# A change to a kernel

A Trainium2 kernel in raw Bass. Each change is traced through the code before it is run; then its result is given, and at the end why.

## The inputs

From the reference program:

~~~python
D_MODEL = 1024
BATCH = 1
SEQ = 256
DEPTH = 2
HEAD_DIM_ATTN = 64
N_HEADS_SB = 8
N_HEADS_DIL = 8
WIDTH_SB = N_HEADS_SB * HEAD_DIM_ATTN
WIDTH_DIL = N_HEADS_DIL * HEAD_DIM_ATTN
ATTN_WIDTH = WIDTH_SB + WIDTH_DIL
DIL_CONFIGS = ((128, 1), (512, 4), (2048, 16))
Q_BLOCK = 128
NUM_BUCKETS = 32
MAX_DISTANCE = 2048
N_HEADS_MLSTM = 8
HEAD_DIM_MLSTM = D_MODEL // N_HEADS_MLSTM
MLSTM_WIDTH = N_HEADS_MLSTM * HEAD_DIM_MLSTM
MLSTM_CHUNK = 128
CONV_WIDTH = 4
FORGET_BIAS_LO = 3.0
FORGET_BIAS_HI = 6.0
D_FF = 2816
N_EVEN = (DEPTH + 1) // 2
N_ODD = DEPTH // 2
EPS = 1e-6
N_EVEN_2 = (DEPTH + 1) // 2
N_ODD_2 = DEPTH // 2
HEAD_DIM = 64
NEG = -1e30
BIG = 1e30
NORM_EPS = 1e-6
N_BUCKETS = 32
MAX_DISTANCE_2 = 1024
N_BIAS_HEADS = 8
NSA_HEADS = 8
NSA_KV_HEADS = 2
NSA_GROUP = NSA_HEADS // NSA_KV_HEADS
CMP_LEN = 32
CMP_STRIDE = 16
CMP_HIDDEN = 256
SLC_BLOCK = 64
SLC_TOPN = 16
NSA_WINDOW = 512
NSA_QBLOCK = 128
MOBA_HEADS = 8
MOBA_BLOCK = 256
MOBA_TOPK = 3
MLA_HEADS = 4
def setup_inputs(seed=0):
    out = dict(first_inputs(seed))
    for name, value in second_inputs(seed + 1).items():
        if name != "x":
            out[name + "_2"] = value
    return out
def setup_inputs(seed=0):
    import zlib
    import numpy as np
    out = dict(_drawn_inputs(seed))
    spreads = {}
    factors = {'mlstm_head_g': 3.473,
     'rel_table_2': 3.129,
     'final_norm_2': 8.362,
     'norm_mix_2': 8.0,
     'norm_ffn_2': 3.498,
     'nsa_pos_k_2': 8.0,
     'nsa_pos_v_2': 8.0,
     'nsa_ck_w1_2': 4.53,
     'nsa_ck_w2_2': 5.074,
     'mla_q_norm_2': 8.0,
     'mla_kv_norm_2': 8.0,
     'mla_w_q_up_2': 3.111,
     'swa_sinks_2': 46.57}
    for name, (base, spread) in spreads.items():
        noise = np.random.default_rng([zlib.crc32(name.encode()), seed]).standard_normal(out[name].shape)
        drawn = base * np.exp(spread * noise) if base else spread * noise
        out[name] = jnp.asarray(drawn.astype(out[name].dtype))
    for name, factor in factors.items():
        out[name] = (out[name] * factor).astype(out[name].dtype)
    return out
~~~

## The kernel

This version passes the check below. Parts that the changes do not touch are left out, as marked.

~~~python
import math
from contextlib import ExitStack
import numpy as np
import concourse.bass as bass
from concourse import mybir
F32 = mybir.dt.float32
F32R = mybir.dt.float32r
ALU = mybir.AluOpType
ACT = mybir.ActivationFunctionType
AX = mybir.AxisListType
P = 128
T = 256
# ... lines 13 to 27 left out
PARTS = 3
LOOP = 6
GAINBUFS = 4
SLOT = 2048
# ... lines 32 to 87 left out
def build(nc, I, out):
    ctx = ExitStack()
    with ctx:
# ... lines 91 to 112 left out
        rw_high = sb("router_high", [P, P], F32R)
        rw_low = sb("router_low", [P, P], F32R)
        stat = sb("stat", [P, 8])
        psum = ctx.enter_context(nc.psum_tensor("psum", [P, 8, 512], F32))
        wh = [sb(f"wh{i}", [P, SLOT], F32R) for i in range(PARTS - 1)]
        wl = [sb(f"wl{i}", [P, SLOT], F32R) for i in range(PARTS - 1)]
        wh.append(nc.alloc_sbuf_tensor_at("wh2", [P, SLOT], F32R, offset=wide_addr))
# ... lines 120 to 124 left out
        piece_used = sem("piece_used")
        freed = sem("slot_freed")
        high = sem("high")
# ... lines 128 to 193 left out
        def moe_chunk(which, layer, c, i):
            e = c // EC if i is None else i + c // EC
# ... lines 196 to 206 left out
        def parts(n, shape):
            k, w = shape
            return [b[n % PARTS][:, 0:k * w].rearrange("p (k w) -> p k w", k=k) for b in (wh, wl)]
# ... lines 210 to 312 left out
        PADDED = [name for name in SOFT if SOFT[name]["pad"] is not None]
        at, steps = 0, 0
        for spec in SOFT.values():
            spec["head0"], spec["step0"], spec["steps"] = at, steps, 3 if spec["pad"] is None else 5
            at, steps = at + spec["heads"], steps + spec["heads"] * spec["steps"]
        STAGES = []
        stream = []
        def add(name, *args, gains=0, pieces=()):
            STAGES.append((name, args, gains))
# ... lines 322 to 326 left out
        for layer in range(2):
# ... lines 328 to 331 left out
            add("ffn", FC, False, pieces=[("ffn", (layer, 0), FC)])
# ... lines 333 to 347 left out
            add("ffn", FC, False, pieces=[("ffn", (layer, 1), FC)])
            add("residual", "norm", 0.5, gains=1)
        for layer in range(2):
# ... lines 351 to 370 left out
            add("ffn", E * EC, True, pieces=[("moe", (layer, 0), E * EC)])
# ... lines 372 to 374 left out
        for name, _, _ in STAGES:
# ... lines 376 to 385 left out
        assert len(GAINS) == sum(s[2] for s in STAGES)
# ... lines 387 to 390 left out
        JOINED = [s > 0 and (name, STAGES[s - 1][0]) in (("norm", "residual"), ("final", "residual"),
                                                         ("turn", "norm"), ("soft", "soft"), ("ffn", "router"),
                                                         ("ffn", "setup"),
                                                         ("residual", "ffn"), ("residual", "outproj"))
                  for s, (name, _, _) in enumerate(STAGES)] + [False]
        CROSSED = [3 * (s - sum(JOINED[1:s + 1])) for s in range(len(STAGES) + 1)]
# ... lines 397 to 402 left out
        def _(sp):
            def load(n, src, shape, i=None):
                if i is not None:
                    sp.wait_ge(freed, i * LOOP + (n - RING + 1))
                elif n >= RING:
# ... lines 408 to 427 left out
            for kind, what, more in stream:
# ... lines 429 to 431 left out
                elif kind == "ffn":
                    chunked(n, lambda which, c, i: ffn_chunk(which, *what, c if i is None else i * 2 + c), more)
# ... lines 434 to 438 left out
        def _(pool):
# ... lines 440 to 502 left out
            for s, (name, args, used) in enumerate(STAGES):
# ... lines 504 to 529 left out
                if name == "ffn" and INSTANCE[s] in ADA_TURNS:
# ... lines 531 to 537 left out
                for _ in range(used):
# ... lines 539 to 544 left out
        for name, args, _ in STAGES:
            PIECE0.append(n_piece)
            SQ0.append(n_sq)
            n_piece += (3 * args[0] if name == "ffn" else len(PROJ[args[0]]) if name == "project"
                        else SLOTS.get(name, 0))
            n_sq += 2 if name in ("norm", "final") or (name == "residual" and args[0] == "norm") else 0
        SPLIT0 = [PIECE0[s] - sum(SLOTS.get(n, 0) for n, _, _ in STAGES[:s] if n != "outproj")
                  for s in range(len(STAGES))]
        SPREAD0 = [sum(a[0] in ("ada", "gate") for n, a, _ in STAGES[:s] if n in ("norm", "residual"))
                   for s in range(len(STAGES))]
        def early(s):
            if s < len(STAGES) and STAGES[s][0] == "outproj":
                return [GU] * max(0, 2 - PIECE0[s] % PARTS)
            if s >= len(STAGES) or STAGES[s][0] not in ("ffn", "project"):
                return []
            if STAGES[s][0] == "ffn":
                return [GU] * (3 if STAGES[s][1][1] else 2)
            return [(KT, n) for n in WIDTHS[STAGES[s][1][0]][0:2]]
        def early_lows(s):
            return 1 if STAGES[s - 1][0] == "turn" else len(early(s))
        def ran(s, *names):
            return sum(n in names for n, _, _ in STAGES[:s])
        def wait_tile(eng, s, t):
            if t == 0:
                eng.wait_ge(tile_done, ran(s, "residual") + 1)
            else:
                eng.wait_ge(piece_used, PIECE0[s])
        def k_gate(s):
            return sum(n == "residual" and a[0] == "gate" for n, a, _ in STAGES[:s])
        GAIN0 = [sum(u for _, _, u in STAGES[:s]) for s in range(len(STAGES))]
        EXTRA = {"setup": 7 * 16, "mlstm": 10 * 16, "even": 16 * 16, "odd": 18 * 16}
        def ffn_bases(k):
            if k < 4:
                return k * FC, 3 * k * FC
            return 4 * FC + (k - 4) * E * EC, 12 * FC + 4 * (k - 4) * E * EC
        def wait_gain(eng, g):
            eng.wait_ge(gain_in[g % GAINBUFS], 16 * (g // GAINBUFS + 1))
        GB, UB = 4, 6
        route = big[:, 4096:8192]
        routing = big[:, 0:4096].rearrange("p (e t) -> p e t", e=E)
        cv = wide_flat[:, 0:4096].rearrange("p (m t) -> p m t", t=T)
        mE = [wide_flat[:, 4096 + W3 * i:4096 + W3 * (i + 1)] for i in range(2)]
        raw = big[:, 0:TT * H * VW].rearrange("p (t h w) -> p t h w", t=TT, h=H)
        hid = nrm[:, :, :].rearrange("p t (h w) -> p t h w", h=H)
        qm = big[:, O_QM:O_QM + 1536].rearrange("p (t h w) -> p t h w", t=TT, h=MH)
        blocksF = [big[:, N_F + 480 * i:N_F + 480 * (i + 1)].rearrange("p (j v n) -> p j v n", j=16, v=2)
                   for i in range(2)]
        cS = wide_flat[:, 0:256].rearrange("p (h t n) -> p h t n", h=H, t=TT)
        cPT = wide_flat[:, 1024:3072]
        cqT = wide_flat[:, 0:3 * T].rearrange("p (k t) -> p k t", t=T)
        @block.tensor
        def _(pe):
            def mm(out_, lhsT, rhs, start, stop, **kw):
                return pe.matmul(out_, lhsT, rhs, start=start, stop=stop, **kw)
            def piece_in(n, i=None):
                if i is None:
                    pe.wait_ge(loaded[n % RING], slot_count(n))
                else:
                    pe.wait_ge(loaded[n % RING], i * (16 * LOOP // RING) + slot_count(n))
            def used(last, n, i=None):
                last.then_inc(piece_used, 1)
                pe.wait_ge(piece_used, n + 1 if i is None else i * LOOP + (n + 1))
                pe.nop().then_inc(freed, 1)
            def split_in(n, i=None):
                pe.wait_ge(freed, n + 1 if i is None else i * LOOP + (n + 1))
            def three(out_, stationary, moving, first, last):
                (sh, sl), (mh, ml) = stationary, moving
                mm(out_, sh, mh, first, False)
                mm(out_, sh, ml, False, False)
                return mm(out_, sl, mh, False, last)
            def both(ap, *index):
                return [a[index] for a in ap]
            xs = (xh, xl)
            def setup(s, k):
                pe.wait_ge(extra_in, EXTRA["setup"])
                pe.transpose(psum[:, 0, 0:8], aux[0:8, 16:144], ident[0:8, 0:8])
                mm(psum[0:8, 1, 0:W3], aux[0:32, 0:8], big[0:32, 0:W3], True, True)
                mm(psum[0:8, 2, 0:W3], aux[0:32, 8:16], big[0:32, R_REL:R_REL + W3], True, True)
                mm(psum[0:8, 3, :], aux[0:32, 8:16], big[0:32, R_PAD:R_PAD + 512], True, True).then_inc(setup_pe, 1)
            def turn_pads():
                pe.wait_ge(setup_dve, 3)
                for i in range(2):
                    for t in range(TT):
                        lo, at = 383 - P * t, 32 * i + 8 * t
                        pe.transpose(psum[:, 4, at:at + 8], pad_m[i][:, lo + 1:lo + 1 + P], ident[0:8, 0:8])
                        last = pe.transpose(psum[:, 4, at + 16:at + 24], pad_b[i][:, lo:lo + P], ident[0:8, 0:8])
                last.then_inc(setup_pe, 1)
            def flip_pads():
# ... lines 633 to 638 stand in the diff
                    if JOINED[s] and half == 0:
                        pe.wait_ge(normed, 2 * ran(s, "norm") - 2 + t + 1)
                    for i in range(4):
# ... lines 642 to 647 stand in the diff
                steps = 4 if moe else 3
                def gate_up_products(c, i=None):
                    if c >= 2:
                        v = h0 + steps * (c - 1)
                        pe.wait_ge(hidden, v if i is None else i * (2 * steps) + v)
                    for which, bank in (("g", GB + c % 2), ("u", UB + c % 2)):
                        n = chunk_piece(n0, which, c, chunks)
                        split_in(n, i)
                        w = parts(n, GU)
                        for f in range(2):
                            for kt in range(KT):
                                last = three(psum[:, bank, f * T:(f + 1) * T],
                                             both(w, slice(0, P), kt, slice(f * P, (f + 1) * P)),
                                             both(xs, slice(0, P), kt, slice(0, T)), kt == 0, kt == KT - 1)
                        last.then_inc(piece_used, 1)
                def down_products(c, i=None):
                    v = h0 + steps * (c + 1)
                    pe.wait_ge(hidden, v if i is None else i * (2 * steps) + v)
                    n = chunk_piece(n0, "d", c, chunks)
                    split_in(n, i)
                    w, h = parts(n, DN), (hh[c % 2], hl[c % 2])
                    def product(f, t, half):
                        return three(psum[:, 2 * t + half, :],
                                     both(h, slice(0, P), f, slice(t * P, (t + 1) * P)),
                                     both(w, slice(0, P), f, slice(half * 512, (half + 1) * 512)),
                                     c == 0 and f == 0, c == chunks - 1 and f == 1)
                    if c < chunks - 1:
                        for f in range(2):
                            for t in range(TT):
                                for half in range(2):
                                    last = product(f, t, half)
                        last.then_inc(piece_used, 1)
                    else:
                        for t in range(TT):
                            for half in range(2):
                                for f in range(2):
                                    last = product(f, t, half)
                            last.then_inc(tile_done if t == 0 else piece_used, 1)
                gate_up_products(0)
                gate_up_products(1)
                if moe:
                    spread_routing(k - 4)
                down_products(0)
                with pe.Fori(0, loop_pairs(chunks)) as i:
                    for c in (1, 2):
                        gate_up_products(c + 1, i)
                        down_products(c, i)
                for c in range(1 + 2 * loop_pairs(chunks), chunks):
                    if c + 1 < chunks:
                        gate_up_products(c + 1)
                    down_products(c)
            def project(s, k, name):
                widths = WIDTHS[name]
                for j, pieces in enumerate(PROJ[name]):
                    n = PIECE0[s] + j
                    if j >= 4:
                        pe.wait_ge(proj_read, PROJ_AT[name] + j - 3)
                    split_in(n)
                    w = parts(n, (KT, widths[j]))
                    at = 0
                    for kind, c, m, _, _ in pieces:
                        for t in range(TT if kind in ("N", "V") else m // P):
                            for kt in range(KT):
                                if kind in ("N", "V"):
                                    width, a, b = m, both(xs, slice(0, P), kt, slice(t * P, (t + 1) * P)), \
                                        both(w, slice(0, P), kt, slice(c, c + m))
                                else:
                                    width, b, a = T, both(xs, slice(0, P), kt, slice(0, T)), \
                                        both(w, slice(0, P), kt, slice(c + t * P, c + (t + 1) * P))
                                last = three(psum[:, j % 4, at:at + width], a, b, kt == 0, kt == KT - 1)
                            at += width
                    last.then_inc(piece_used, 1)
            def outproj(s, k):
                for j in range(4):
                    n = PIECE0[s] + j
                    split_in(n)
                    w = parts(n, GU)
                    for t in range(TT):
                        for kt in range(KT):
                            last = three(psum[:, 2 * t + j // 2, (j % 2) * 256:(j % 2 + 1) * 256],
# ... lines 728 to 732 left out
            def stick(s, k):
                def scores(h):
# ... lines 735 to 738 left out
                    mm(psum[:, h % 2, 0:T], key[:, 0:P], q, True, True)
                    mm(psum[:, h % 2, T:W3], key[:, P:T], q[:, P:T], True, True).then_inc(stick_pe, 1)
                def later(h):
# ... lines 742 to 745 left out
                    mm(psum[:, b, 0:T], const[:, C_AFTER:C_AFTER + P], sp_h[:, 0:T], True, False,
                       skip_group_check=True)
                    mm(psum[:, b, P:T], const[:, C_ONES:C_ONES + P], sp_h[:, T:W3], False, True,
                       skip_group_check=True)
                    mm(psum[:, b, T:W3], const[:, C_AFTER:C_AFTER + P], sp_h[:, T:W3], True, True)\
                        .then_inc(stick_pe, 1)
                def values(h):
# ... lines 753 to 755 left out
                    mm(psum[:, 4, 64 * h:64 * h + 64], w[:, 0:P], v[:, 0], True, True)
                    mm(psum[:, 5, 64 * h:64 * h + 64], w[:, P:T], v[:, 0], True, False)
                    return mm(psum[:, 5, 64 * h:64 * h + 64], w[:, T:W3], v[:, 1], False, True)
# ... lines 759 to 765 left out
            def soft_attention(s, k, name):
                a = SOFT[name]
                h0, s0, n, dv = a["head0"], a["step0"], a["steps"], a["dv"]
                def scores(h):
                    if h >= 2:
                        pe.wait_ge(biased, s0 + n * (h - 2) + 1)
                    elif JOINED[s]:
                        pe.wait_ge(biased, s0)
                    parts = a["parts"](h)
                    for lo, hi, t in ((0, P, 0), (P, W3, 1)):
                        for i, (q, key) in enumerate(parts):
                            last = mm(psum[:, h % 2, lo:hi], q[:, t * P:(t + 1) * P], key[:, 0:hi - lo],
                                      i == 0, i == len(parts) - 1)
                    last.then_inc(score, 1)
                def turn_probs(h):
                    pe.wait_ge(expd, 2 * (h0 + h + 1))
                    if h >= 2 or JOINED[s]:
                        pe.wait_ge(p_read, h0 + h - 1)
                    for i in range(3):
                        last = pe.transpose(psum[:, 2 + h % 2, i * P:(i + 1) * P],
                                            wide[:, 0, h, i * P:(i + 1) * P], ident)
                    last.then_inc(p_turned, 1)
                def values(h):
                    pe.wait_ge(p_read, h0 + h + 1)
                    if JOINED[s] and h == 0:
                        pe.wait_ge(scaled, 2 * ran(s, "soft"))
                    p, c = PT[h % 2], slice(h * dv, (h + 1) * dv)
                    mm(psum[:, 4, c], p[:, 0:P], a["v"](h, 0), True, True)
                    mm(psum[:, 5, c], p[:, P:T], a["v"](h, 0), True, False)
                    mm(psum[:, 5, c], p[:, T:W3], a["v"](h, 1), False, True).then_inc(headout, 1)
                scores(0)
                scores(1)
                for h in range(a["heads"]):
                    turn_probs(h)
                    if h + 2 < a["heads"]:
                        scores(h + 2)
                    if h >= 1:
                        values(h - 1)
                values(a["heads"] - 1)
            def gates(s, k):
                pe.wait_ge(extra_in, EXTRA["mlstm"])
                pe.transpose(psum[:, 0, 0:64], aux[0:64, 16:144], ident[0:64, 0:64])
                for t in range(TT):
                    for i in range(2):
                        at = S_MG + 16 * t + 8 * i
                        last = pe.transpose(psum[0:8, 2 + i, t * P:(t + 1) * P], small[:, at:at + 8], ident)
                last.then_inc(gates_pe, 1)
                pe.wait_ge(gates_act, 2)
                for t in range(TT):
                    pe.transpose(psum[:, 1, 8 * t:8 * t + 8], aux[0:8, A_G + t * P:A_G + (t + 1) * P], ident[0:8, 0:8])
                    last = pe.transpose(psum[:, 1, 16 + 8 * t:24 + 8 * t],
                                        aux[0:8, A_F + t * P:A_F + (t + 1) * P], ident[0:8, 0:8])
                last.then_inc(gates_pe, 1)
            def mlstm(s, k):
                def products(h):
                    if h >= 2:
                        pe.wait_ge(ml_dve, 4 * (h - 1))
                    mm(psum[:, h % 2, 0:T], spread(ident[0:8, h], 1, P), aux[0:8, A_L:A_L + T], True, True)\
                        .then_inc(ml_pe, 1)
                    mm(psum[:, 2 + h % 2, 0:T], cv[:, 8 + h, 0:P], cv[:, h, :], True, True)
                    mm(psum[:, 2 + h % 2, T:W3], cv[:, 8 + h, P:T], cv[:, h, P:T], True, True).then_inc(ml_pe, 1)
                def values(h):
                    pe.wait_ge(ml_dve, 4 * (h + 1))
                    if h >= 2:
                        pe.wait_ge(ml_act, 2 * h - 1)
                    p, b = PT[h % 2], 4 + h % 2
                    mm(psum[:, b, 0:VW], p[:, 0:P], vM[:, 0, h, :], True, True)
                    mm(psum[:, b, VW:2 * VW], p[:, P:T], vM[:, 0, h, :], True, False)
                    mm(psum[:, b, VW:2 * VW], p[:, T:W3], vM[:, 1, h, :], False, True).then_inc(ml_pe, 1)
                products(0)
                for h in range(H):
                    if h + 1 < H:
                        products(h + 1)
                    values(h)
            def spread_vector(g, bank):
                wait_gain(pe, g)
                for half in range(2):
                    last = mm(psum[:, bank + half, :], const[:, C_ONES:C_ONES + P],
                              gain[g % GAINBUFS][:, half * 512:(half + 1) * 512], True, True)
                return last
            def norm(s, k, m):
                if m is not None:
                    if k_gate(s):
                        pe.wait_ge(gate_copied, k_gate(s))
                    spread_vector(GAIN0[s] + 1, 4)
                    spread_vector(GAIN0[s] + 2, 6).then_inc(spread_pe, 1)
                elif k == 1:
                    flip_pads()
            def residual(s, k, kind, coef):
                if k == 0:
# ... lines 856 to 861 stand in the diff
                pe.transpose(psum[:, 0, 32:64], aux[0:32, P:2 * P], ident[0:32, 0:32]).then_inc(comp_pe, 1)
                pe.wait_ge(comp_dve, 9)
                for i in range(2):
                    for half in range(2):
                        n = PIECE0[s] + 2 * i + half
                        piece_in(n)
                        w = slot(n, GU)
                        for kt in range(KT):
                            j = half * KT + kt
                            last = mm(psum[0:30, 1 + i, 0:256], blocksF[i][:, j, :, :], w[:, kt, :],
                                      j == 0, j == 15)
                        used(last, n)
                pe.wait_ge(comp_act, 1)
                for i in range(2):
                    for half in range(2):
                        at = N_U + 256 * i + P * half
                        last = pe.transpose(psum[:, 3, (2 * i + half) * 30:(2 * i + half + 1) * 30],
                                            big[0:30, at:at + P], ident[0:30, 0:30])
                last.then_inc(comp_pe, 1)
                pe.wait_ge(comp_dve, 10)
                for v in range(2):
                    for half in range(2):
                        g = N_GT + 30 * half + NCMP * v
                        mm(psum[64 * v:64 * v + 64, 4, 0:NCMP], aux[:, 256 + 64 * half:320 + 64 * half],
                           big[:, g:g + NCMP], half == 0, half == 1)
                for v in range(2):
                    for half in range(2):
                        g = N_GT + 60 + 30 * half + NCMP * v
                        last = mm(psum[0:NCMP, 5, 64 * v:64 * v + 64], big[:, g:g + NCMP],
                                  aux[:, 384 + 64 * half:448 + 64 * half], half == 0, half == 1)
                last.then_inc(comp_pe, 1)
            def cmp_attention(s, k):
                for h in range(H):
                    p0, c = 64 * (h // 4), N_Q + (h % 4) * T
                    for t in range(TT):
                        at = (2 * h + t) * 16
                        last = mm(psum[:, (0, 7)[h // 4], at:at + NCMP], big[p0:p0 + 64, c + t * P:c + (t + 1) * P],
                                  big[p0:p0 + 64, N_KCMP:N_KCMP + NCMP], True, True)
                last.then_inc(cmp_pe, 1)
                pe.wait_ge(cmp_act, 2)
                for i in range(2 * H):
                    last = pe.transpose(psum[0:NCMP, 1 + i // 4, (i % 4) * P:(i % 4 + 1) * P],
                                        cS[:, i // 2, i % 2, 0:NCMP], ident)
                last.then_inc(cmp_pe, 1)
                pe.wait_ge(cmp_act, 3)
                for h in range(H):
                    for t in range(TT):
                        i = 2 * h + t
                        v = N_VCMP + 64 * (h // 4)
                        last = mm(psum[:, 5 + t, 64 * h:64 * h + 64], cPT[0:NCMP, i * P:(i + 1) * P],
                                  big[0:NCMP, v:v + 64], True, True)
                last.then_inc(cmp_pe, 1)
            def latent(s, k):
                pe.wait_ge(lat_dve, 1)
                for t in range(TT):
                    for i in range(2):
                        pe.transpose(psum[:, 0, i * T + t * P:i * T + (t + 1) * P],
                                     big_n(O_CQ, 256)[:, t, i * P:(i + 1) * P], ident)
                    last = pe.transpose(psum[:, 1, t * P:(t + 1) * P], big_n(O_CKV, P)[:, t, :], ident)
                last.then_inc(lat_pe, 1)
                pe.wait_ge(lat_dve, 2)
                n = PIECE0[s]
                piece_in(n)
                w = slot(n, (2, 768))
                for t in range(TT):
                    for lo, hi in ((0, 512), (512, 768)):
                        for i in range(2):
                            last = mm(psum[:, 2 + 2 * t + lo // 512, 0:hi - lo], cqT[:, i, t * P:(t + 1) * P],
                                      w[:, i, lo:hi], i == 0, i == 1)
                used(last, n)
                piece_in(n + 1)
                w = slot(n + 1, (1, 1024))
                for t in range(TT):
                    for half in range(2):
                        last = mm(psum[:, (6, 0)[t] + half, :], cqT[:, 2, t * P:(t + 1) * P],
                                  w[:, 0, half * 512:(half + 1) * 512], True, True)
                used(last, n + 1)
                pe.wait_ge(lat_act, 3)
                pe.wait_ge(lat_dve, 3)
                for h in range(MH):
# ... lines 942 to 949 left out
            def router(s, k):
                for t in range(TT):
                    for kt in range(KT):
                        last = three(psum[:, 0, E * t:E * t + E], both(xs, slice(0, P), kt, slice(t * P, (t + 1) * P)),
                                     both((rw_high, rw_low), slice(0, P), slice(E * kt, E * kt + E)),
                                     kt == 0, kt == KT - 1)
                last.then_inc(route_pe, 1)
            def spread_routing(k):
# ... lines 958 to 961 left out
                for j in range(2):
# ... lines 963 to 965 left out
                    for e in range(E // 2):
                        last = mm(psum[:, e // 2, (e % 2) * T:(e % 2 + 1) * T],
                                  spread(ident[0:E, e + j * E // 2], 1, P), route[0:E, 1024:1024 + T], True, True)
                    last.then_inc(route_pe, 1)
            fns = {"setup": setup, "turn": turn, "ffn": ffn, "project": project, "outproj": outproj,
# ... lines 971 to 974 left out
            for s, (name, args, _) in enumerate(STAGES):
# ... lines 976 to 979 left out
        def _(act):
# ... lines 981 to 985 left out
            def high_part(n, shape, i=None):
                act.wait_ge(loaded[n % RING], slot_count(n) if i is None
                            else i * (16 * LOOP // RING) + slot_count(n))
                if n >= PARTS:
                    v = n - PARTS + 1
                    act.wait_ge(piece_used, v if i is None else i * LOOP + v)
                w = shape[0] * shape[1]
                act.activation(wh[n % PARTS][:, 0:w], ring[n % RING][:, 0:w], ACT.Copy).then_inc(high, 1)
# ... lines 994 to 1019 left out
            def ffn(s, k, chunks, moe):
# ... lines 1021 to 1025 left out
                def silu_of_gate(c, i=None):
                    v = chunk_piece(n0, "g", c, chunks) + 1
                    act.wait_ge(piece_used, v if i is None else i * LOOP + v)
                    if c >= 2:
                        v = h0 + n * (c - 1)
                        act.wait_ge(hidden, v if i is None else i * (2 * n) + v)
# ... lines 1032 to 1053 left out
            def project(s, k, name):
                widths = WIDTHS[name]
                act.wait_ge(ada_out, 16 * {"attn": 3, "mlstm": 9}.get(name, 12))
                for j, pieces in enumerate(PROJ[name]):
# ... lines 1058 to 1061 left out
                    for kind, c, m, dst, scale in pieces:
# ... lines 1063 to 1065 left out
                        elif kind == "V":
                            src = psum[:, b, 0:512].rearrange("p (t h w) -> p t h w", t=TT, h=2)
                        elif kind == "TT":
                            src = psum[:, b, 0:512]
                        elif kind == "T":
# ... lines 1071 to 1106 left out
            def soft_attention(s, k, name):
# ... lines 1108 to 1118 left out
                if a["pad"] is not None:
# ... lines 1120 to 1200 left out
            fns = {"setup": setup, "norm": norm, "turn": turn, "ffn": ffn, "project": project,
# ... lines 1202 to 1205 left out
            for s, (name, args, _) in enumerate(STAGES):
                if name in fns:
                    fns[name](s, INSTANCE[s], *args)
                if name in ("ffn", "outproj"):
# ... lines 1210 to 1214 left out
        def _(dve):
# ... lines 1216 to 1225 left out
            def setup(s, k):
# ... lines 1227 to 1231 left out
                link(dve.tensor_copy(rw_high[:, :], small[:, S_RW:S_RW + P]))
                tt(rw_low[:, :], small[:, S_RW:S_RW + P], rw_high[:, :].bitcast(F32), ALU.subtract)
# ... lines 1234 to 1264 left out
            def norm(s, k, m):
# ... lines 1266 to 1268 left out
                for t in range(TT):
# ... lines 1270 to 1274 left out
                    if m is None:
# ... lines 1276 to 1282 left out
                for _ in range(1 if m is None else 3):
# ... lines 1284 to 1295 left out
            def low_part(s, n, shape, i=None):
                v = SPLIT0[s] + n - PIECE0[s] + 1
                dve.wait_ge(high, v if i is None else i * LOOP + v)
                w = shape[0] * shape[1]
                tt(wl[n % PARTS][:, 0:w], ring[n % RING][:, 0:w], wh[n % PARTS][:, 0:w].bitcast(F32), ALU.subtract)\
# ... lines 1301 to 1308 left out
            def ffn(s, k, chunks, moe):
# ... lines 1310 to 1314 left out
                def hidden_features(c, i=None, e=None):
                    def at(v, per_pair):
                        return v if i is None else i * per_pair + v
# ... lines 1318 to 1333 left out
                def step(c, i=None, e=None):
# ... lines 1335 to 1338 left out
                    if moe and i is None and c == 0:
# ... lines 1340 to 1405 left out
            def biased_scores(name, h):
# ... lines 1407 to 1418 left out
                if a["pad"] is not None:
# ... lines 1420 to 1422 left out
            def soft_attention(s, k, name):
# ... lines 1424 to 1445 left out
                if a["pad"] is not None:
# ... lines 1447 to 1453 left out
                if a["gate"] is not None:
                    link(tt(inv, inv, gate_of(a["gate"]), ALU.mult))
                if JOINED[s + 1]:
                    biased_scores(STAGES[s + 1][1][0], 0)
                    biased_scores(STAGES[s + 1][1][0], 1)
                dve.wait_ge(headout, h0 + heads)
                for t in range(TT):
# ... lines 1461 to 1463 left out
                    if a["gate"] is None:
# ... lines 1465 to 1687 left out
            fns = {"setup": setup, "norm": norm, "turn": turn, "ffn": ffn, "project": project,
# ... lines 1689 to 1693 left out
            for s, (name, args, _) in enumerate(STAGES):
# ... lines 1695 to 1709 left out
    I = {name: nc.dram_tensor(f"in_{name}", a.shape, F32, kind="ExternalInput").ap() for name, a in arrays.items()}
# ... lines 1711 to 1714 left out
~~~

## The check

Each version is built for the chip and then run in the instruction-level simulator with its race detector on. The run must end, and the outputs must be finite and agree with the reference within bounds. A version can fail by a data race, a semaphore race, a deadlock, NaN or inf, wrong values, a read of memory that it has not written, or a refusal by the build. The simulator fills memory that was never written with NaN and refuses most reads of bytes that still belong to an earlier tile.

## Change 1, to the kernel above

~~~diff
--- before.py
+++ after.py
@@ -633,6 +633,9 @@
                 pe.wait_ge(setup_dve, 4)
                 mm(psum[:, 5, 0:64], const[:, C_FLIP:C_FLIP + P], small[:, S_PAD:S_PAD + 64], True, True)\
                     .then_inc(setup_pe, 1)
+            def keep_running(n):
+                for _ in range(n):
+                    mm(psum[:, 7, 0:P], rw_high[:, :], rw_high[:, :], True, True)
             def turn(s, k):
                 for q in range(4):
                     t, half = q // 2, q % 2
@@ -642,6 +645,8 @@
                         f = (4 * half + i) * P
                         last = pe.transpose(psum[:, q, i * P:(i + 1) * P], nrm[:, t, f:f + P], ident)
                     last.then_inc(turned, 1)
+                if STAGES[s + 1][0] == "ffn" and k > 0:
+                    keep_running(24)
             def ffn(s, k, chunks, moe):
                 n0 = PIECE0[s]
                 c0, h0 = ffn_bases(k)
@@ -856,6 +861,8 @@
                     turn_pads()
                 if kind == "gate":
                     spread_vector(GAIN0[s], 4).then_inc(spread_pe, 1)
+                elif STAGES[s + 1][1][0] is None:
+                    keep_running(36)
             def compress(s, k):
                 pe.wait_ge(extra_in, EXTRA["even"])
                 pe.transpose(psum[:, 0, 0:32], aux[0:32, 0:P], ident[0:32, 0:32])
~~~

### Trace

1. Hunks in order.
 - Hunk 1 adds `keep_running(n)`: n matmuls into `psum[:, 7, 0:P]`, both operands `rw_high[:, :]`, start and stop True, no semaphore.
 - Hunk 2 calls it 24 times at the end of `turn` when the next stage is `ffn` and k > 0.
 - Hunk 3 calls it 36 times in a `residual` that is not "gate" and whose next stage has `None` as first argument.

2. Operand legality. `rw_high` is `[P, P]` F32R in SBUF, and `router` already uses it as a matmul operand. K=128, M=128, N=128 gives 512 bytes per partition inside the 2 KiB of bank 7. The tensor is written whole by `dve.tensor_copy(rw_high[:, :], small[:, S_RW:S_RW + P])`, so no column stays NaN. Each matmul is its own group, so it overwrites.

3. Is `rw_high` written before the first read? The earliest candidate is residual k=0, after the first ffn. There `turn_pads()` comes first and begins with `pe.wait_ge(setup_dve, 3)`. The preceding ffn also waited on `hidden`, which DVE raises after `setup` ("ffn","setup" is in the JOINED list). The copy is wrapped in `link(...)` and the following subtract reads `rw_high`. The body of `link` is left out, but a same-engine read needs the copy complete. For turn, k=0 is excluded by `k > 0`, so the turn ahead of `setup` never reads it. Turn k=1 and later lie behind the first ffn.

4. Is anyone still reading bank 7 at the residual after an ffn? Up banks are `UB + c % 2` with UB=6, so odd chunks use bank 7. If FC = 2816/256 = 11, the last chunk c=10 uses bank 6 and c=9 uses bank 7. `down_products(9)` waits `hidden` at h0+3·10, and `down_products(10)` waits h0+33. For c=1 the wait is h0+6. All steps on the up bank have ended before the final down products are issued, so the 36 matmuls cannot meet that DVE read. The final results sit at `psum[:, 2 * t + half, :]`, banks 0 to 3, so the residual's reads share no bank with 7.

5. Residual after `outproj`: results go to `2 * t + j // 2`, again banks 0 to 3. Of the first loop's candidates between, `project` uses `j % 4`, soft attention 0 to 5, stick (as printed) 0, 1, 4, 5 plus a `b` set on an unseen line, and `mlstm` 0 to 5 (4+h%2). Bank 7 also serves `cmp_attention` (`(0, 7)[h // 4]`) and `latent` (6+1). The former's scores are followed by `pe.wait_ge(cmp_act, 2)`; the latter by waits on `lat_act` and `lat_dve` at 3. Both precede the residual of their own mixer.

6. Bank 7 as gain spread: `spread_vector(GAIN0[s] + 2, 6)` fills banks 6 and 7 in a norm with `m` not None. Could the 24 matmuls of turn overwrite or collide with that? Such norms would have to precede a turn followed by `ffn`. JOINED lists ("ffn", "router"), and the second loop's `ffn` is moe, so its turn is expected to go to `router`; the exact stage lines are left out. Even directly after such a norm, the turn waits `normed` up to its tiles when joined, before the transposes. In hunk 3, a next norm with m set is not `None`, so nothing is added before the spread.

7. During turn, ACT or DVE evacuate `psum[:, q]`, q=0..3. The added writes touch only bank 7. A collision needs the same bank and quadrant, so there is none.

8. Next use of bank 7: `gate_up_products(1)` writes it with start at kt == 0. Matmuls start and complete in program order, as the Trainium skill's TensorE page states. The reader of chunk 1 waits on `piece_used` of a later matmul, hence sees the product, not the filler. The filler's first_mm clears bits only in bank 7, where no group is open. Residual's filler likewise leaves `flip_pads` in bank 5 untouched.

9. Does any count move? No `then_inc` is added, and `turned`, `piece_used`, `tile_done` keep their increments on the same instructions. No wait is added, so no new cycle can form.

10. Build indexing: `STAGES[s + 1][1][0]` fails on an empty tuple. A norm takes `m`, so it has an argument. The final stage's arguments and the last residual's kind are left out; with kind "gate" the `elif` is not evaluated. The printed `k_gate` and `gate_copied` fit gate residuals in the second half, but this stays unproved.

11. Weighing: the riskiest new access is the write of bank 7 after an ffn, closed by `pe.wait_ge(hidden, ...)` in `down_products`. The remaining doubt is the unseen last residual and the stage list. No fault is established in the printed lines; the forecast is that the version passes.

Verdict before the run: it passes the check (chance of passing: 87 in 100).

### Result

The version passed the check. It also gave the right result on a Trainium2 chip.

## Why change 1 passed

A near version failed with a data race:

~~~text
RaceCondition: Single-core race (core 0)
WRITE(wh0) without proper synchronization with prior op READ(wh0) which is PE instruction #1384, but this WRITE is only synchronized with PE instructions through #1340.
Prior Instruction I-2003 :  PE Matmult out=[dt.float32@psum_set+3584:[[4096, 128], [1, 256]]] in=[dt.float32r@wh0_set:[[2048, 128], [1, 256]], dt.float32r@wh0_set:[[2048, 128], [1, 128]]] start_tensor_calc=True stop_tensor_calc=True tile_size=(128, 128) tile_position=(0, 0) 
[cut]
~~~

From that version to this one:

~~~diff
--- before.py
+++ after.py
@@ -636,5 +636,5 @@
             def keep_running(n):
                 for _ in range(n):
-                    mm(psum[:, 7, 0:256], wh[0][:, 0:P], wh[0][:, 0:256], True, True)
+                    mm(psum[:, 7, 0:P], rw_high[:, :], rw_high[:, :], True, True)
             def turn(s, k):
                 for q in range(4):
~~~

The new risk is a PE read with no increment of its own. `keep_running` has no `then_inc`, so its operand must be a buffer that no engine refills, or one whose refill is ordered after the fillers, for example by a wait for the increment of a PE matmul or drain issued after them. Among the printed lines, `rw_high` is written only in `setup`, by `link(dve.tensor_copy(rw_high[:, :], small[:, S_RW:S_RW + P]))`. The residual with k == 0 calls `turn_pads()`, whose `pe.wait_ge(setup_dve, 3)` comes before its fillers.

The near version read `wh[0]` instead. That buffer is recycled: `high_part` waits for `loaded`, which tells of the DMA, and on the PE side only for `act.wait_ge(piece_used, v ...)`, and then writes `wh[n % PARTS]`. `piece_used` is raised by product matmuls, so it does not cover fillers issued after them. The message shows this: the read of wh0 is PE instruction #1384, while the write is ordered only through #1340. Its output `psum_set+3584` is 7 × 512, bank 7, both of its inputs are wh0, and start and stop are both True. An up product also writes bank 7 but takes `xs` as its moving operand, so the read is a filler.

The deciding rule comes from the code and the message: a refill must be ordered after every read of the old bytes. Bank 7 also holds. Printed residual inputs lie in banks 0 to 3, the up-projection readers are covered by the `hidden` waits, and the Trainium skill's TensorE page says matmuls complete in program order, so the next `gate_up_products(1)` overwrites the filler. This version passed in the simulator and gave the right result on a chip.

The trace in hindsight. The forecast was right. Steps 4 and 8 settled bank 7, and step 3 settled the first read of `rw_high`. What is missing is the other side: steps 2 and 3 ask only whether the tensor "is written whole" and early enough, never whether something rewrites it after the fillers, which is the hazard the near version met. Step 4's chunk count, "If FC = 2816/256 = 11", is an assumption, since the definition is left out. Step 5's closing of `latent` and `cmp_attention`, and step 7's readers of banks 0 to 3, rest on lines left out. The result settles step 10's doubt: indexing `STAGES[s + 1][1][0]` built. It also shows that no unseen bank 7 access raced in the checked run.

To carry over. When filler matmuls without an increment are added, check each operand for a later refill and whether the refill's wait counts the filler; here a once-written tensor was safe and the recycled `wh[0]` was not.
